# A change to a kernel

A Trainium2 kernel in Tile. Each change is traced through the code before it is run; then its result is given, and at the end why.

## The inputs

From the reference program:

~~~python
D_MODEL = 1024
BATCH = 1
SEQ = 2048
DEPTH = 1
N_MIXERS = 4
EPS = 1e-6
CONV_WIDTH = 31
HGRN_EXPAND = 128
HGRN_HEADS = D_MODEL // HGRN_EXPAND
HGRN_CHUNK = 64
POOL_WINDOWS = (2, 4, 8, 16)
POOL_GROUPS = len(POOL_WINDOWS)
POOL_DIM = D_MODEL // POOL_GROUPS
SB_HEADS = 16
SB_HEAD_DIM = D_MODEL // SB_HEADS
SB_BLOCK = 128
MOE_GROUPS = 4
MOE_EXPERTS_PER_GROUP = 8
MOE_EXPERTS = MOE_GROUPS * MOE_EXPERTS_PER_GROUP
MOE_TOP_K = 2
MOE_HIDDEN = D_MODEL // 2
MOE_BLOCK = 128
kernel_name = "hybrid_interleaved_conv_hgrn2_pool_stickbreak_hmoe"
_drawn_inputs = setup_inputs
def setup_inputs(seed: int = 0) -> dict:
    key = jax.random.key(seed)
    ks = iter(jax.random.split(key, 40))
    def nrm(shape, scale):
        return jax.random.normal(next(ks), shape, jnp.float32) * scale
    D = D_MODEL
    NA, NB, NC, ND = (_n_layers_of(m) for m in range(N_MIXERS))
    inv = D ** -0.5
    E, F = MOE_EXPERTS, MOE_HIDDEN
    return {
        "x": nrm((BATCH, SEQ, D), 1.0),
        "c": nrm((BATCH, D), 1.0),
        "ada_w": nrm((DEPTH, D, 6 * D), 0.5 * inv),
        "ada_b": nrm((DEPTH, 6 * D), 0.02),
        "norm_mix_g": 1.0 + nrm((DEPTH, D), 0.05),
        "norm_ffn_g": 1.0 + nrm((DEPTH, D), 0.05),
        "final_g": 1.0 + nrm((D,), 0.05),
        "conv_w_in": nrm((NA, D, 2 * D), inv),
        "conv_b_in": nrm((NA, 2 * D), 0.02),
        "conv_w_dw": nrm((NA, CONV_WIDTH, D), CONV_WIDTH ** -0.5),
        "conv_b_dw": nrm((NA, D), 0.02),
        "conv_ln_g": 1.0 + nrm((NA, D), 0.05),
        "conv_ln_b": nrm((NA, D), 0.02),
        "conv_w_out": nrm((NA, D, D), inv),
        "hgrn_w_in": nrm((NB, D, 4 * D), inv),
        "hgrn_lb_logits": nrm((DEPTH, D), 0.5),
        "hgrn_norm_g": 1.0 + nrm((NB, D), 0.05),
        "hgrn_w_out": nrm((NB, D, D), inv),
        "pool_w": nrm((NC, POOL_GROUPS, POOL_DIM, POOL_DIM), POOL_DIM ** -0.5),
        "pool_b": nrm((NC, D), 0.02),
        "pool_scale": 1.0 + nrm((NC, D), 0.1),
        "sb_w_qkv": nrm((ND, D, 3 * D), inv),
        "sb_w_out": nrm((ND, D, D), inv),
        "moe_w_rg": nrm((DEPTH, D, MOE_GROUPS), inv),
        "moe_b_rg": nrm((DEPTH, MOE_GROUPS), 0.01),
        "moe_w_re": nrm((DEPTH, D, E), inv),
        "moe_b_re": nrm((DEPTH, E), 0.01),
        "moe_w_gate": nrm((DEPTH, E, D, F), inv),
        "moe_w_up": nrm((DEPTH, E, D, F), inv),
        "moe_w_down": nrm((DEPTH, E, F, D), F ** -0.5),
    }
def setup_inputs(seed=0):
    import zlib
    import numpy as np
    out = dict(_drawn_inputs(seed))
    spreads = {}
    factors = {'ada_b': 2.886,
     'norm_mix_g': 4.592,
     'norm_ffn_g': 3.051,
     'conv_b_in': 8.0,
     'conv_b_dw': 7.935,
     'conv_ln_g': 4.365,
     'conv_ln_b': 8.0,
     'moe_b_rg': 8.0,
     'moe_b_re': 8.0}
    for name, (base, spread) in spreads.items():
        noise = np.random.default_rng([zlib.crc32(name.encode()), seed]).standard_normal(out[name].shape)
        drawn = base * np.exp(spread * noise) if base else spread * noise
        out[name] = __import__('jax').numpy.asarray(drawn.astype(out[name].dtype))
    for name, factor in factors.items():
        out[name] = (out[name] * factor).astype(out[name].dtype)
    return out
~~~

## The kernel

This version passes the check below. Parts that the changes do not touch are left out, as marked.

~~~python
import math
from contextlib import ExitStack
import concourse.bass as bass
import concourse.tile as tile
from concourse import mybir
from concourse._compat import with_exitstack
from concourse.bass import ds
F32 = mybir.dt.float32
F16 = mybir.dt.float16
F32R = mybir.dt.float32r
BF16 = mybir.dt.bfloat16
I32 = mybir.dt.int32
U32 = mybir.dt.uint32
AF = mybir.ActivationFunctionType
OP = mybir.AluOpType
AX = mybir.AxisListType
PSUM = bass.MemoryType.PSUM
DRAM = bass.MemoryType.DRAM
P = 128
T = 2048
D = 1024
KD = D // P
F = 512
KF = F // P
E = 32
OUT_ROWS = T + P
G = 4
EG = 8
NT = T // P
CH = 512
N = [512, 512, 512, 512]
NCH = len(N)
NS = NCH * KD
PIECES = [(c, 0, n) for c, n in enumerate(N)]
PIECES[-1:] = [(len(N) - 1, h * N[-1] // 2, N[-1] // 2) for h in range(2)]
T0 = [sum(N[:c]) for c in range(NCH)]
TPC = [n // P for n in N]
W = 31
HALO = W - 1
EPS = 1e-6
PROFILE = ([(3, 32), (3, 0), (2, 64), (2, 32), (2, 0), (1, 64), (1, 64)] + [(1, 32)] * 6 + [(1, 0)] * 9
           + [(0, 64)] * 8 + [(0, 32)] * 2)
EARLY = 2
EREST = PROFILE[0][1]
NEARLY = EARLY * 128 + EREST
NRB = T // P
NOV = T * 2 // P + E
def order():
    small = [p for p in range(E) if not PROFILE[p][0]]
    large = [p for p in range(E) if PROFILE[p][0] and p != LATE]
    steps, ahead = [], AHEAD
    def add(p, b):
        nonlocal ahead
        steps.append((p, b))
        rows = 128 if b >= 0 else PROFILE[p][1]
        ahead += {128: 17.0, 64: 11.5, 32: 6.5}[rows] - 3.0
    while large or small:
        p = None
        if large and (ahead <= 0 or not small or 0 in large):
            p = large.pop(0 if ahead <= LARGE or 0 in large or len(large) < 2 else -1)
        elif small:
            add(small[0], -1)
            ahead -= 17.5
            small.pop(0)
            continue
        n, r = PROFILE[p]
        for b in ([-1] if r else []) + [*range(n)]:
            if b > 0 and (p or b >= EARLY):
                while small and ahead > 0:
                    add(small.pop(0), -1)
                    ahead -= 17.5
            add(p, b)
        ahead -= 17.5
        if not p:
            ahead = AHEAD
    return steps + [(LATE, b) for b in range(PROFILE[LATE][0])]
LATE = 1
assert PROFILE[LATE][1] == 0
AHEAD, LARGE = 0.0, -5.0
ORDER = order()
RAWB, HLB = 5, 12
FIRSTL = 1
LASTU = 600
MOE_URGENT = 600
TAPS = [[(0, 18)] * 3 + [(2, 13)] * 5, [(2, 14)] * KD, [(1, 16)] * KD, [(2, 14)] * 5 + [(4, 7)] * 3]
MAXQ = max(q for t in TAPS for q, _ in t)
RW = CH + 4 * (MAXQ - 1)
WPB, WRB, UPB = 8, 1, 4
TMPB = {"nT": 1, "yo": 1, "acc2": 2, "prod": 3}
BANKS = {"po": 1, "pa": 1, "pg": 1, "tr": 2, "lg": 1, "acc": 1, "out": 1}
LAG_DW, LAG_LN, LAG_OUT = 1, 2, 3
DELAY = 2
AFT = (3, 4)
FIRST_AFTER = 2
URGENT = 1500
COLS = {}
_n = 0
for _name, _w in (("c", KD), ("adab", 48), ("gm", KD), ("gf", KD), ("b_in", 16), ("b_dw", KD),
                  ("ln_g", KD), ("ln_b", KD), ("w_dw", KD * W), ("w_pe", KD * 4 * MAXQ), ("w_r", KD * 36), ("prof", 3)):
    COLS[_name] = (_n, _n + _w)
    _n += _w
NCOLS = _n
class Ring:
    def __init__(s, pool, name, n, *a):
        s.pools, s.next = [pool(f"{name}{i}", 1, *a) for i in range(n)], 0
    def tile(s, shape, dt, name):
        s.next += 1
        return s.pools[(s.next - 1) % len(s.pools)].tile(shape, dt, tag="t", name=name)
@with_exitstack
def moe_kernel(ctx, tc, x, cols, ada, fing, w_in, w_out, b_r, wgu, wd, out):
    nc = tc.nc
    V, S, Q = nc.vector, nc.scalar, nc.gpsimd
    const = ctx.enter_context(tc.tile_pool(name="const", bufs=1, reuse_waits="tile"))
    dram = ctx.enter_context(tc.tile_pool(name="dram", bufs=1, space=DRAM))
    x2acc = dram.tile([T + P, D], F32, name="x2acc")
    x1n_d = dram.tile([T, D], F32, name="x1n_d")
    wi_d = dram.tile([2, KD, 2, P, 4 * 256], F32, name="wi_d")
    wo_d = dram.tile([2, KD, P, D], F32, name="wo_d")
    g2_d = dram.tile([1, D], F32, name="g2_d")
    u_d = dram.tile([KD, P, HALO + T], F32, name="u_d")
    tab_d = dram.tile([E * P * NRB, 3], I32, name="tab_d")
    ov_d = dram.tile([NOV, 3], I32, name="ov_d")
    tabv = tab_d[:].rearrange("(e o b) c -> e o b c", o=P, b=NRB)
    p1 = ExitStack()
    def ct(shape, dt=F32, name=None):
        return const.tile(shape, dt, name=name)
# ... lines 127 to 129 left out
    def col(name):
        a, b = COLS[name]
        return colt[:, a:b]
# ... lines 133 to 178 left out
    def pool(name, bufs=1, stack=None, **kw):
        return (stack or p1).enter_context(tc.tile_pool(name=name, bufs=bufs, reuse_waits="tile", **kw))
# ... lines 181 to 192 left out
    zp = pool("zp", KD)
    right = ExitStack()
    wr = pool("wr", WRB, right, side="right")
    rp = pool("rp", 1, right, side="right")
    up = pool("up", UPB, right, side="right")
    last_bank = ExitStack()
    ps = {tag: pool("ps_" + tag, n, space=PSUM, **({"stack": last_bank, "side": "right"} if tag == "out" else {}))
          for tag, n in BANKS.items()}
    wr2 = c1.tile([P, KD, 64], F32, name="wr2")
    two = c1.tile([P, 36], F32, name="two")
    V.tensor_tensor(two[:], ident[:, :36], ident[:, 64:100], op=OP.add)
    halo = c0.tile([P, KD, HALO], F32, name="halo")
    V.memset(halo[:], 0.0)
    ent = c2.tile([P, NT, 2, 3], I32, name="ent")
    Q.iota(ent[:].rearrange("p i q c -> p i (q c)"), pattern=[[P, NT], [0, 6]], base=0, channel_multiplier=1)
    ini = c0.tile([P, NRB, 3], I32, name="ini")
    V.memset(ini[:].bitcast(F32), 0.0)
    Q.iota(ini[:, :, 1], pattern=[[0, NRB]], base=T, channel_multiplier=1)
    ebase = c2.tile([P, E], F32, name="ebase")
    V.tensor_scalar(ebase[:], iota_row[:, :E], float(P * NRB), None, op0=OP.mult)
    euler = c2.tile([P, 4 * (G + 1)], F32, name="euler")
    V.memset(euler[:], math.e)
    def urgent(offset=URGENT):
        return tc.high_priority(offset=offset)
    def group(name, slot):
        return grp[slot].tile([P, 4, D], F32, tag="grp", name=name)
    def bank(tag, name):
        return ps[tag].tile([P, 512], F32, tag=tag, name=name)
    def tmp(tag, name, shape=(P, 512), dt=F32):
        return sp[tag].tile(list(shape), dt, tag=tag, name=name)
    def raw(name, early):
        pool, tag = (zp, "zz") if early else (wr, name)
        return pool.tile([P, D], F32, tag=tag, name=name)
    def rsqrt(dst, src, n, scale, tag="ms"):
        m = sm.tile([P, 4], F32, tag=tag, name="ms")
        V.tensor_scalar(m[:, :n], src, scale, EPS, op0=OP.mult, op1=OP.add)
        Q.tensor_tensor(dst, m[:, :n], mhalf[:, :n], op=OP.pow)
    ca32 = c0.tile([P, KD, 32], F32, name="ca32")
    V.tensor_copy(ca32[:], ca[:, :, None].to_broadcast([P, KD, 32]))
    def mod_block(b, early, banks=("out", "out")):
        with urgent():
            if banks[0] == "po":
                r = wp.tile([P, D], F32, tag="w", name="adar")
            else:
                r = raw("adar", early)
            nc.sync.dma_start(r[:], ada[b])
            pb = bank(banks[0], "modps")
# ... lines 240 to 249 left out
    def prep_load(c):
        xs = group("xs", c == 1)
        t0 = T0[c] // P
        if c == 1:
            with tc.issue_after(u_stores[2].ins):
                nc.sync.dma_start(xs[:, :TPC[c], :], x[T0[c]:T0[c] + N[c], :].rearrange("(i p) d -> p i d", p=P))
        elif c == 0:
            for i in range(TPC[c]):
                nc.sync.dma_start(xs[:, i, :], x[(t0 + i) * P:(t0 + i + 1) * P, :])
        else:
            nc.sync.dma_start(xs[:, :TPC[c], :], x[T0[c]:T0[c] + N[c], :].rearrange("(i p) d -> p i d", p=P))
        return xs
    def prep_norm(c, xs):
        with urgent():
            ss = sm.tile([P, 4], F32, tag="ss", name="ss")
            rs = sm.tile([P, 4], F32, tag="rs", name="rs")
            for i in range(TPC[c]):
                junk = tmp("nT", "junk", (P, D), BF16)
                S.activation(junk[:], xs[:, i, :], AF.Square, accum_out=ss[:, i:i + 1])
            rsqrt(rs[:, :TPC[c]], ss[:, :TPC[c]], TPC[c], 1.0 / D)
            for i in range(TPC[c]):
                S.activation(xs[:, i, :], xs[:, i, :], AF.Copy, scale=rs[:, i:i + 1])
    def parts(a):
        return a.rearrange("p (i q) -> p i q", q=P)
    def split(v, h, l):
        S.activation(h, v, AF.Copy)
        V.tensor_tensor(l, v, h.bitcast(F32), op=OP.subtract)
    def prep_tr(c, xs, k):
        with urgent():
            n = N[c]
            pb = bank("tr", "xT")
            for i in range(TPC[c]):
                nc.tensor.transpose(pb[:, i * P:(i + 1) * P], xs[:, i, k * P:(k + 1) * P], ident[:])
            h = hp[f"hh{k}"].tile([P, CH], F32R, name="hh", tag="h")
            l = hp[f"hl{k}"].tile([P, CH], F32R, name="hl", tag="h")
            v = xs[:, :TPC[c], k * P:(k + 1) * P]
            S.activation(v, parts(pb[:, :n]), AF.Identity, bias=modc[:, k:k + 1], scale=A1[:, k:k + 1])
            split(v, parts(h[:, :n]), parts(l[:, :n]))
            hT[k] = (h, l)
    def w_unit(c, src, dst, priority=1500):
        with urgent(priority):
            h = wp.tile([P, D], F32R, tag="w", name="wh")
            l = wp.tile([P, D], F32R, tag="w", name="wl")
            if c == 0:
                r = raw("wraw", src.tensor.name == w_in.tensor.name)
                nc.sync.dma_start(r[:], src)
                S.activation(h[:], r[:], AF.Copy)
                V.tensor_tensor(l[:], r[:], h[:].bitcast(F32), op=OP.subtract)
# ... lines 298 to 303 left out
    def gemm(po, w, xx, n):
        for k in range(KD):
            xh, xl = xx[k]
            wh, wl = (w[m][:, k * P:(k + 1) * P] if len(w) == 2 else w[2 * m + k // 4][:, k % 4 * P:(k % 4 + 1) * P]
                      for m in range(2))
            nc.tensor.matmul(po[:, :n], wh, xh[:, :n], start=(k == 0), stop=False)
            nc.tensor.matmul(po[:, :n], wh, xl[:, :n], start=False, stop=False)
            nc.tensor.matmul(po[:, :n], wl, xh[:, :n], start=False, stop=(k == KD - 1))
    def w_last(j):
        if j < KD // 2:
            return w_unit(NCH - 1, None, (wo_d[0, j], wo_d[1, j]), 1)
        w = []
        for m, tag in enumerate(("hh", "hl")):
            for h in range(2):
                t = hp[f"{tag}{2 * j + h - KD}"].tile([P, CH], F32R, name="wlast", tag="h")
                nc.sync.dma_start(t[:].bitcast(F32), wo_d[m, j][:, h * 512:(h + 1) * 512])
                w.append(t)
        return w
    u_stores = {}
    def conv_in(c, j):
        n = N[c]
        u = up.tile([P, HALO + CH], F32, tag="u", name="u")
        uv = u[:, HALO:HALO + n]
        pg = bank("pg", "pg")
        gemm(pg, w_unit(c, w_in[j, 1], (wi_d[0, j, 1], wi_d[1, j, 1])), hT, n)
        with urgent():
            V.tensor_copy(u[:, :HALO], halo[:, j, :])
            S.activation(uv, pg[:, :n], AF.Tanh, bias=bh[:, 8 + j:9 + j], scale=0.5)
        pa = bank("pa", "pa")
        gemm(pa, w_unit(c, w_in[j, 0], (wi_d[0, j, 0], wi_d[1, j, 0])), hT, n)
# ... lines 334 to 340 left out
    d32 = sm.tile([P, 32], F32, tag="d32", name="d32", bufs=1)
# ... lines 342 to 347 left out
    def pe_taps(c, j, acc):
        n = N[c]
        nq = TAPS[c][j][0]
        rw = n + 4 * (nq - 1)
        if c * KD + j == NS - 1:
            last = group("R", 0)[:].rearrange("p i d -> p (i d)")
            R = last[:, 4 * (D - RW):].rearrange("p (g w) -> p g w", g=4)
            Wd = last[:, 4 * (D - RW) - 128 * MAXQ:4 * (D - RW)].rearrange("p (q c) -> p q c", c=32)
        else:
            R = rp.tile([P, 4, RW], F32, tag="R", name="R")
            Wd = wdp.tile(shw, F32, tag="Wd", name="Wd")
        wj = col("w_pe")[:, j * 4 * MAXQ:(j + 1) * 4 * MAXQ]
        with urgent():
            Q.tensor_tensor(Wd[:, :, :], d32[:, None, :].to_broadcast(shw), wj[:, :, None].to_broadcast(shw), op=OP.mult)
            for s in range(4):
                rows[c * KD + j] = nc.sync.dma_start(R[32 * s:32 * s + 32, :, :rw],
                                  u_d[j][:, T0[c] + s:T0[c] + s + rw].rearrange("(g c) w -> c g w", g=4))
        for q in range(nq):
            for g in range(4):
# ... lines 367 to 369 left out
    def dw(c, j, u):
# ... lines 371 to 373 left out
        if TAPS[c][j][0]:
            acc = bank("pg" if c * KD + j == NS - 1 else "acc", "acc")
            pe_taps(c, j, acc)
        t0 = 4 * TAPS[c][j][0]
# ... lines 378 to 389 left out
        y = yp.tile([P, 512], F32, tag="y", name="y")
# ... lines 391 to 400 left out
    def shared(c, kind, make):
        if (c, kind) not in kept:
            kept[c, kind] = make()
        return kept[c, kind]
    kept = {}
    def layer_norm(c, o, n, ys):
        with urgent():
            i0, ni = o // P, n // P
            mv = sm.tile([P, 4, 2], F32, tag="mv", name="mv")
            t = shared(c, "t", lambda: group("t", 0))
            for i in range(i0, i0 + ni):
                st = sm.tile([P, 2, 6], F32, tag="st", name="st")
# ... lines 413 to 421 left out
                rstd = sm.tile([P, 1], F32, tag="rstd", name="rstd")
                nmr = sm.tile([P, 1], F32, tag="nmr", name="nmr")
# ... lines 424 to 427 left out
            for k in range(KD):
# ... lines 429 to 431 left out
                zz = shared(c, f"z{k}", lambda: zp.tile([P, 2, CH], F32R, tag="zz", name="zz"))
                z[k] = (zz[:, 0, o:o + n], zz[:, 1, o:o + n])
                v = t[:, i0:i0 + ni, k * P:(k + 1) * P]
                S.activation(v, parts(pb[:, :n]), AF.Silu, bias=col("ln_b")[:, k:k + 1], scale=col("ln_g")[:, k:k + 1])
                split(v, *(parts(a) for a in z[k]))
            return z
    def conv_out_load(c, o, n):
        if (c, o, n) == PIECES[-2]:
            xr = xq.tile([P, n // P, D], F32, name="xr")[:]
        else:
            xr = group("xr", 1)[:, :n // P, :]
        for i in range(n // P):
            nc.sync.dma_start(xr[:, i, :], x[T0[c] + o + i * P:T0[c] + o + (i + 1) * P, :])
        return xr, bank("lg" if o == 0 else "acc", "lg")
    def conv_out(c, o, n, j, z, xr, lg):
# ... lines 447 to 450 left out
        with urgent():
# ... lines 452 to 457 left out
            V.tensor_tensor(xv, pb[:, :n].rearrange("p (i d) -> p i d", d=P), xv, op=OP.add)
            pb = bank("pg" if end else "out", "nT")
            for i in range(n // P):
                nc.tensor.transpose(pb[:, i * P:(i + 1) * P], xr[:, i, j * P:(j + 1) * P], ident[:])
# ... lines 462 to 466 left out
    def finish(c, o, n, xr, lg):
# ... lines 468 to 470 left out
        ss = sm.tile([P, 4], F32, tag="ss", name="ss2")
        rs = sm.tile([P, 4], F32, tag="rs", name="rs2")
# ... lines 473 to 479 left out
        L = sm.tile([P, 4, 36], F32, tag="L", name="L")
# ... lines 481 to 489 left out
    def router_bank(c, o):
        return "acc" if c == NCH - 2 else "tr" if (c, o) == PIECES[-2][:2] else "out"
    def first_max(dst, src, mx, n, w):
        shp = [P, n, w]
        V.tensor_tensor(dst, src, mx[:, :, None].to_broadcast(shp), op=OP.is_equal)
        V.tensor_tensor(dst, dst, desc[:, None, EG - w:].to_broadcast(shp), op=OP.mult)
        m = sm.tile([P, 4], F32, tag="fm", name="fm")
        V.tensor_reduce(m[:, :n], dst, axis=AX.X, op=OP.max)
        V.tensor_tensor(dst, dst, m[:, :n, None].to_broadcast(shp), op=OP.is_equal)
    def routing(c, o, nt, L):
        n = nt // P
        L = L[:, :n, :]
        def st(shape, name, dt=F32):
            return rt4.tile(shape, dt, name=name, tag=name) if n == 4 else sm.tile(shape, dt, tag=name + "2", name=name, bufs=1)
# ... lines 504 to 519 left out
        M = st([P, 2, n, E], "M", BF16)
# ... lines 521 to 527 left out
    def routing_end(c, o, n, L, st, vals, M, Ms):
# ... lines 529 to 531 left out
        for i in range(n):
            sl = slice(i * E, (i + 1) * E)
            nc.tensor.matmul(pk[:, sl], upper[:], Ms[:, i, :], start=True, stop=False)
            cp = sm.tile([P, E], BF16, tag="cp", name="cp")
# ... lines 536 to 563 left out
        for i in range(n):
            for q in range(2):
                d = Q.indirect_dma_start(out=tab_d[:, :], out_offset=bass.IndirectOffsetOnAxis(ap=hi[:, q, i:i + 1].bitcast(U32), axis=0),
                                         in_=ent[:, i0 + i, q, :], in_offset=None).ins
                end = len(writes) == 2 * n - 1
                for w in writes:
                    if end:
                        tc.add_manual_dep(d, w.name, sync, reason="all of the table's entries")
                    else:
                        tc.declare_no_dep(d, w.name, reason="other places of the table")
                if writes and not end:
                    tc.add_manual_dep(d, table_end[0].name, sync, reason="the table as it was")
# ... lines 576 to 578 left out
    def first_expert():
        with urgent():
            pc = bank("acc", "pcs")
            nc.tensor.matmul(pc[:, :E], ones_bf[:], Cpre[:], start=True, stop=True)
            k = sm.tile([P, 2, E], F32, tag="fk", name="fk", bufs=1)
            V.scalar_tensor_tensor(k[:, 0], pc[:, :E], float(E), iota_row[:, :E], op0=OP.mult, op1=OP.subtract)
            V.tensor_reduce(e0[:, 0:1], k[:, 0], axis=AX.X, op=OP.max)
            V.tensor_scalar(oh0[:], k[:, 0], e0[:, 0:1], None, op0=OP.is_equal)
            V.tensor_tensor(k[:, 1], oh0[:], iota_row[:, :E], op=OP.mult)
            V.tensor_reduce(e0[:, 1:2], k[:, 1], axis=AX.X, op=OP.add)
            V.tensor_copy(E0[:], e0[0:1, 1:2])
    def first_rows():
        with urgent():
            pc = bank("acc", "pcs")
            nc.tensor.matmul(pc[:, :E], ones_bf[:], Cpre[:], start=True, stop=True)
            k = sm.tile([P, 2, E], F32, tag="fk", name="fk", bufs=1)
            V.tensor_tensor(k[:, 0], oh0[:], pc[:, :E], op=OP.mult)
            V.tensor_reduce(e0[:, 0:1], k[:, 0], axis=AX.X, op=OP.add)
            d = sm.tile([P, 1 + EARLY], F32, tag="fd", name="fd", bufs=1)
# ... lines 598 to 602 left out
            ft = ep.tile([P, EARLY, 3], I32, name="fte")
            nc.sync.dma_start(ft[:], tabv[ds(e, 1), :, 0:EARLY, :].rearrange("e o b c -> (e o) b c"))
            rt = ep.tile([P, 3], I32, name="rte")
            small_rows(rt, e, EARLY, EREST)
            for b in range(-1, EARLY):
                m = P // EREST if b < 0 else 1
                t = rt if b < 0 else ft[:, b, :]
                xg = ep.tile([P, D // m], F32, name=f"xge{b + 1}")
# ... lines 611 to 617 left out
    def small_rows(rt, e, b, rest):
        m = P // rest
        for g in range(m):
            nc.sync.dma_start(rt[g * rest:(g + 1) * rest, :], tabv[ds(e, 1), 0:rest, b, :].rearrange("e o c -> (e o) c"))
        V.tensor_scalar(rt[:, 0:2], rt[:, 0:2], float(m), pgrp[m][:], op0=OP.mult, op1=OP.add)
    wrv = col("w_r").rearrange("p (k n) -> p k n", k=KD)
    def mod_A2():
        V.scalar_tensor_tensor(A2[:], modc[:, 32:40], 1.0, col("gf"), op0=OP.add, op1=OP.mult)
        V.memset(wr2[:], 0.0)
        V.tensor_tensor(wr2[:, :, :36], wrv, A2[:, :, None].to_broadcast([P, KD, 36]), op=OP.mult)
    def mod_end():
        pc = bank("out", "pc")
        row = sm.tile([1, 2, 36], F32, tag="brt", name="brt", bufs=1)
        nc.sync.dma_start(row[:, 0], b_r)
        for k in range(KD):
            nc.tensor.matmul(pc[:1, :36], modc[:, 24 + k:25 + k], wrv[:, k, :], start=(k == 0), stop=(k == KD - 1))
        V.tensor_tensor(row[:, 1], pc[:1, :36], row[:, 0], op=OP.add)
        pc = bank("out", "pcb")
        nc.tensor.matmul(pc[:, :36], ones_f[0:1, :], row[:, 1], start=True, stop=True)
        V.tensor_copy(cst[:], pc[:, :36])
    def mod_g2():
        pb = bank("out", "g2t")
        nc.tensor.transpose(pb[:KD, :P], modc[:, 40:48], ident[:])
        g2 = sm.tile([KD, P], F32, tag="g2r", name="g2r", bufs=1)
        V.tensor_copy(g2[:], pb[:KD, :P])
        nc.scalar.dma_start(g2_d[:].rearrange("o (k p) -> (o k) p", p=P), g2[:])
        zt = tmp("yo", "zt")
        V.memset(zt[:], 0.0)
        for h in range(2):
            nc.scalar.dma_start(x2acc[T:T + P, h * 512:(h + 1) * 512], zt[:])
            nc.scalar.dma_start(out[T:T + P, h * 512:(h + 1) * 512], zt[:])
# ... lines 649 to 657 left out
    mods = list(range(16, 24)) + list(range(32, 40)) + list(range(24, 32)) + list(range(40, 48))
    us, ys, zs, outs, ends = {}, {}, {}, {}, []
    done = 0
    def begin(piece):
        c, o, n = piece
        zs[piece] = layer_norm(c, o, n, [ys[c * KD + k] for k in range(KD)])
        outs[piece] = conv_out_load(c, o, n)
    def part(piece, j):
        conv_out(*piece, j, zs[piece], *outs[piece])
        if j == KD - 1:
            return routing(*piece, finish(*piece, *outs[piece]))
    for s in range(NS + LAG_OUT):
        c, j = divmod(s, KD)
        if s < NS:
            us[s] = conv_in(c, j)
            if c + 1 < NCH:
                if j == 4:
                    xs = prep_load(c + 1)
                    if c == 0:
                        with tc.issue_after(u_stores[4].ins):
                            table_end[0] = nc.sync.dma_start(tab_d[:].rearrange("(e o b) c -> o e (b c)", o=P, b=NRB),
                                              ini[:].rearrange("p b c -> p (b c)")[:, None, :].to_broadcast([P, E, NRB * 3])).ins
                if j == 5:
                    prep_norm(c + 1, xs)
# ... lines 682 to 691 left out
        if 1 <= co < NCH:
            ends.append((s + DELAY, part(PIECES[co - 1], jo)))
        while ends and (ends[0][0] <= s or s == NS + LAG_OUT - 1):
            f = ends.pop(0)[1]
            if f:
# ... lines 697 to 700 left out
        for _ in range(2 if s < KD else 1 if s >= LAG_OUT + KD - 1 else 0):
            if mods:
                mod_block(mods.pop(0), s < KD)
                if not mods:
                    mod_g2()
        if s == KD:
# ... lines 707 to 711 left out
    ep = ctx.enter_context(tc.tile_pool(name="ep", bufs=1, side="right", reuse_waits="tile"))
    xq = pool("xq", side="right")
    with tc.issue_after(rows[NS - 2].ins), tc.issue_after(rows[NS - 1].ins):
        wlast = [w_last(j) for j in range(KD)]
    g2t = {m: ep.tile([P, D // m], F32, name=f"g2t{m}") for m in (1, 2, 4)}
# ... lines 717 to 729 left out
    n_ovt = ct([1, 1], I32, name="n_ovt")
    p2 = ExitStack()
    tb = p2.enter_context(tc.tile_pool(name="tb", bufs=1, reuse_waits="tile"))
    def tt(shape, name, dt=F32):
        return tb.tile(shape, dt, name=name)
    used = [0]
    def pst(shape, name):
        used[0] += shape[1]
        return spare[:shape[0], used[0] - shape[1]:used[0]]
    io = iota_row[:E, :E]
    with tc.high_priority(offset=URGENT):
# ... lines 741 to 756 left out
        PM = tt([E, E], "PM")
# ... lines 758 to 777 left out
    po = pst([E, 1], "povs")
    nc.tensor.matmul(po, upper[:E, :E], novb[:], start=True, stop=True)
    V.tensor_copy(nov[:, 1:2], po)
    V.tensor_tensor(nov[:, 2:3], nov[:, 0:1], nov[:, 1:2], op=OP.add)
    ov = tt([E, 3 * NOV + 1], "ov")
    iv = iota_row[:E, :NOV]
    mk = tt([E, NOV], "mk")
    ib = tt([E, NOV], "ib")
    V.tensor_scalar(mk[:], iv, nov[:, 1:2], None, op0=OP.is_ge)
    V.scalar_tensor_tensor(mk[:], iv, nov[:, 2:3], mk[:], op0=OP.is_lt, op1=OP.mult)
    V.tensor_scalar(ov[:, :NOV], mk[:], ce[:, 1:2], None, op0=OP.mult)
    V.tensor_scalar(ib[:], iv, nov[:, 1:2], nfull, op0=OP.subtract, op1=OP.add)
    V.tensor_tensor(ov[:, NOV:2 * NOV], ib[:], mk[:], op=OP.mult)
    V.tensor_scalar(ib[:], iv, nov[:, 1:2], rest, op0=OP.is_equal, op1=OP.mult)
    V.tensor_tensor(ov[:, 2 * NOV:3 * NOV], ib[:], mk[:], op=OP.mult)
    V.tensor_copy(ov[:, 3 * NOV:], nov[:, 0:1])
    pv = pst([1, 3 * NOV + 1], "pov")
    nc.tensor.matmul(pv, ones_f[:, 0:1], ov[:], start=True, stop=True)
    ovi = tt([1, 3 * NOV], "ovi", I32)
    V.tensor_copy(ovi[:], pv[:, :3 * NOV])
    V.tensor_copy(n_ovt[:], pv[:, 3 * NOV:])
    Q.dma_start(ov_d[:].rearrange("(o n) c -> o c n", o=1), ovi[:].rearrange("p (c n) -> p c n", c=3),
                allow_slow_non_contiguous=True)
    p2.close()
    last_bank.close()
    p3 = ExitStack()
    xg = Ring(pool, "xg", 3, p3)
    xg.next = 1
    xr = pool("xr", 1, p3)
    xp = pool("xp", 2, p3)
    xt = pool("xt", 2, p3)
    rw = pool("rw", RAWB, p3)
    hl = [pool(f"wx{n}", 1, p3) for n in range(HLB)]
    ps_g = p3.enter_context(tc.tile_pool(name="ps_g", bufs=3, space=PSUM, reuse_waits="tile"))
    ps_x = p3.enter_context(tc.tile_pool(name="ps_x", bufs=3, space=PSUM, reuse_waits="tile"))
    ps_d = p3.enter_context(tc.tile_pool(name="ps_d", bufs=2, space=PSUM, reuse_waits="tile"))
    es, tix = {0: first}, {}
    loads, scattered = [], []
    def number(p):
        if p not in es:
            with tc.issue_after(loads[-1].ins):
                es[p] = nc.sync.value_load(Ei[0:1, p:p + 1], min_val=0, max_val=E - 1)
        return es[p]
    def load_table(p):
        nf, rest = PROFILE[p]
        ft = rt = None
        if nf:
            ft = xr.tile([P, 4, 3], I32, tag="ft", name="ft", bufs=4)
            if p:
                nc.sync.dma_start(ft[:, :nf, :], tabv[ds(number(p), 1), :, 0:nf, :].rearrange("e o b c -> (e o) b c"))
            else:
                for b in range(EARLY, nf):
                    for o, c, n in ((0, b, EREST), (P - EREST, b + 1, 0)):
                        nc.sync.dma_start(ft[o:o + (P - EREST if n else EREST), b, :],
                                          tabv[ds(number(p), 1), n:(P if n else EREST), c, :].rearrange("e o c -> (e o) c"))
        if p and rest:
            rt = xr.tile([P, 3], I32, tag="rt", name="rt", bufs=4)
            small_rows(rt, number(p), nf, rest)
        tix[p] = ft, rt
    def load_expert(p, tiles=range(6)):
        e = number(p)
        raws, parts = ws.setdefault(p, ([], []))
        for n in tiles:
            src, o = (wgu, n * 2048) if n < 4 else (wd, (n - 4) * 2048)
            r = rw.tile([P, 2048], F32, tag="raw", name="wraw")
            with tc.high_priority(offset=0 if len(ws) > 1 else 3 * URGENT):
                loads.append(nc.sync.dma_start(r[:], src[ds(e, 1), :, o:o + 2048].rearrange("o p n -> (o p) n")))
            raws.append((r,))
            if p is not None and PROFILE[p][0]:
                h = hl[2 * n].tile([P, 2048], F32R, tag="hl", name="wh")
                l = hl[2 * n + 1].tile([P, 2048], F32R, tag="hl", name="wl")
                for q in range(2):
                    o = slice(q * 1024, (q + 1) * 1024)
                    S.activation(h[:, o], r[:, o], AF.Copy)
                    (Q if len(ws) == 1 and n % 3 == 2 else V).tensor_tensor(l[:, o], r[:, o], h[:, o].bitcast(F32), op=OP.subtract)
                parts.append((h, l))
    class Step:
        def __init__(s, p, b, m, split=None):
            s.p, s.b, s.m, s.split = p, b, m, m == 1 if split is None else split
            s.w = P // m
            s.n = D // m
        def entry(s, t):
            s.gi, s.si, s.gate = (t[:, q:q + 1].bitcast(F32 if q == 2 else U32) for q in range(3))
        def gather(s):
            if s.p == 0 and s.b in early:
                t, s.xg = early[s.b]
                s.entry(t)
                return
            if s.p not in tix:
                load_table(s.p)
            ft, rt = tix[s.p]
            t = ft[:, s.b, :] if s.split else rt
            s.entry(t)
            s.fetch()
        def fetch(s):
            s.xg = xg.tile([P, D], F32, name="xg")
            Q.indirect_dma_start(out=s.xg[:, :s.n], out_offset=None, in_=x1n_d[:].rearrange("t (m n) -> (t m) n", m=s.m),
                                 in_offset=bass.IndirectOffsetOnAxis(ap=s.gi, axis=0))
        def x_tr(s):
            m, nk = s.m, KD // s.m
            s.xh = xt.tile([P, KD, P], F32R if s.split else F32, tag="xh", name="xh")
            if s.split:
                s.xl = xt.tile([P, KD, P], F32R, tag="xl", name="xl")
            for k0 in range(0, nk, 4):
                nq = min(4, nk)
                ps = ps_x.tile([P, 4, P], F32, tag="x", name="psx")
                for q in range(nq):
                    nc.tensor.transpose(ps[:, q, :], s.xg[:, (k0 + q) * P:(k0 + q + 1) * P], ident[:])
                sl = slice(k0, k0 + nq)
                if m == 1:
                    for q in range(nq):
                        k = k0 + q
                        S.activation(ps[:, q, :], ps[:, q, :], AF.Identity, bias=modc[:, 24 + k:25 + k],
                                     scale=A2[:, k:k + 1])
                else:
                    v = ps[:, :nq, :].rearrange("p q (g t) -> p q g t", g=m)
                    shp = [P, nq, m, s.w]
                    def pk(a):
                        return a.rearrange("p (g q) -> p q g", g=m)[:, :, :, None].to_broadcast(shp)
                    V.tensor_tensor(v, v, pk(A2[:]), op=OP.mult)
                    dst = s.xh[:, sl, :].rearrange("p q (g t) -> p q g t", g=m)
                    V.tensor_tensor(dst, v, pk(modc[:, 24:32]), op=OP.add)
                if m == 1:
                    S.activation(s.xh[:, sl, :], ps[:, :nq, :], AF.Copy)
                if s.split:
                    V.tensor_tensor(s.xl[:, sl, :], ps[:, :nq, :], s.xh[:, sl, :].bitcast(F32), op=OP.subtract)
        def products(s, outs, parts, ws, k, nk, first, last):
            m, w, n = s.m, s.w, s.n
            per = nk // m
            q, g = k % per, k // per
            st = [t[:, q, g * w:(g + 1) * w] for t in parts]
            pairs = [(0, 0), (1, 0), (0, 1)] if s.split else [(0, 0)]
            for x, y in pairs:
                a, z = first and (x, y) == (0, 0), last and (x, y) == pairs[-1]
                for o in range(max(2, m)):
                    c = n if m > 1 else 512
                    mv = ws[y][:, (k % 2) * D + o * c:(k % 2) * D + (o + 1) * c]
                    if m == 1:
                        nc.tensor.matmul(outs[o][:], st[x], mv, start=a, stop=z)
                    else:
                        nc.tensor.matmul(outs[0][o * w:(o + 1) * w, :n], st[x], mv, start=a, stop=z,
                                         tile_position=(0, o * w))
        def gate_up(s, ks):
            if 0 in ks:
                s.pg = [ps_g.tile([P, 512], F32, tag="g", name="pg") for _ in range(2 if s.m == 1 else 1)]
            parts = (s.xh, s.xl) if s.split else (s.xh,)
            for k in ks:
                s.products(s.pg, parts, ws[s.p][s.split][k // 2], k, KD, k == 0, k == KD - 1)
        def act(s):
            s.hid = xp.tile([P, F], F32, tag="sg", name="sg")
            w = min(2, 4 // s.m)
            for i, ps in enumerate(s.pg):
                v = ps[:, :w * 256].rearrange("p (q a n) -> p q a n", a=2, n=P)
                o = s.hid[:, i * 256:i * 256 + w * P].rearrange("p (q n) -> p q n", n=P)
                S.activation(o, v[:, :, 0, :], AF.Silu)
                V.scalar_tensor_tensor(o, v[:, :, 1, :], s.gate, o, op0=OP.mult, op1=OP.mult)
        def hid_tr(s):
            nk = KF // s.m
            ps = ps_x.tile([P, KF, P], F32, tag="x", name="psh")
            for q in range(nk):
                nc.tensor.transpose(ps[:, q, :], s.hid[:, q * P:(q + 1) * P], ident[:])
            s.hh = xp.tile([P, KF, P], F32R if s.split else F32, tag="hh", name="hidh")
            S.activation(s.hh[:, :nk, :], ps[:, :nk, :], AF.Copy)
            if s.split:
                s.hlo = xp.tile([P, KF, P], F32R, tag="hlo", name="hidl")
                V.tensor_tensor(s.hlo[:, :nk, :], ps[:, :nk, :], s.hh[:, :nk, :].bitcast(F32), op=OP.subtract)
        def down(s):
            ys = xp.tile([P, D], F32, tag="ys", name="ys")
            n = min(512, s.n)
            outs = [ps_d.tile([P, 512], F32, tag="d", name="pd") for _ in range(2 if s.m == 1 else 1)]
            parts = (s.hh, s.hlo) if s.split else (s.hh,)
            for k in range(KF):
                s.products(outs, parts, ws[s.p][s.split][4 + k // 2], k, KF, k == 0, k == KF - 1)
            with tc.high_priority(offset=MOE_URGENT):
                for i, ps in enumerate(outs):
                    sl = slice(i * n, (i + 1) * n)
                    V.tensor_tensor(ys[:, sl], ps[:, :n], g2t[s.m][:, sl], op=OP.mult)
            s.ys = ys
            if s.p != LATE:
                Q.indirect_dma_start(out=x2acc[:].rearrange("t (m n) -> (t m) n", m=s.m),
                                     out_offset=bass.IndirectOffsetOnAxis(ap=s.si, axis=0),
                                     in_=ys[:, :s.n], in_offset=None, compute_op=OP.add)
        def norm(s):
            xa = xg.tile([P, D], F32, name="xa")
            at = bass.IndirectOffsetOnAxis(ap=s.si, axis=0)
            Q.indirect_dma_start(out=xa[:], out_offset=None, in_=x2acc[:, :], in_offset=at)
            V.tensor_tensor(s.ys[:], s.ys[:], xa[:], op=OP.add)
            final(xa[:], s.ys[:])
            d = Q.indirect_dma_start(out=out[:, :], out_offset=at, in_=xa[:], in_offset=None)
            for o in scattered:
                tc.declare_no_dep(d.ins, o.ins.name, reason="other rows")
            scattered.append(d)
    steps = []
    for p, b in ORDER:
        steps.append(Step(p, b, 1 if b >= 0 else P // PROFILE[p][1]))
    ws = {}
    def start(s):
        if s.p not in ws:
            load_expert(s.p)
        with tc.high_priority(offset=MOE_URGENT):
            s.x_tr()
    def ahead(n):
        if n < len(steps):
            with tc.high_priority(offset=MOE_URGENT):
                steps[n].gather()
    def further_blocks():
        n_ov = nc.values_load(n_ovt[0:1, 0:1], min_val=0, max_val=NOV)
        with tc.For_i(0, n_ov, 1) as i:
            et = xr.tile([1, 3], I32, tag="et", name="et", bufs=1)
            nc.sync.dma_start(et[:], ov_d[ds(i, 1), :])
            thr = xr.tile([P, 1], I32, tag="thr", name="thr", bufs=1)
            nc.sync.dma_start(thr[:], ov_d[ds(i, 1), 2:3].to_broadcast([P, 1]))
            e = nc.sync.value_load(et[0:1, 0:1], min_val=0, max_val=E - 1)
            eb = nc.sync.value_load(et[0:1, 1:2], min_val=0, max_val=NRB - 1)
            ix = xr.tile([P, 3], I32, tag="ix", name="ix", bufs=1)
            nc.sync.dma_start(ix[:], tabv[ds(e, 1), :, ds(eb, 1), :].rearrange("e o b c -> (e o) (b c)"))
            on = xr.tile([P, 3], F32, tag="on", name="on", bufs=1)
            V.tensor_scalar(on[:, 2:3], pcol[:], float(T), None, op0=OP.add)
            V.tensor_copy(on[:, 0:1], thr[:])
            V.tensor_tensor(on[:, 0:1], pcol[:], on[:, 0:1], op=OP.is_ge)
            V.tensor_copy(on[:, 1:2], ix[:, 1:2])
            V.tensor_scalar(on[:, 1:2], on[:, 1:2], on[:, 2:3], on[:, 0:1], op0=OP.subtract, op1=OP.mult)
            V.tensor_tensor(on[:, 1:2], on[:, 1:2], on[:, 2:3], op=OP.add)
            V.tensor_copy(ix[:, 1:2], on[:, 1:2])
            V.tensor_tensor(ix[:, 2:3].bitcast(F32), ix[:, 2:3].bitcast(F32), on[:, 0:1], op=OP.mult)
            es[None] = e
            s = Step(None, 0, 1, False)
            s.entry(ix)
            s.fetch()
            s.x_tr()
            load_expert(None)
            s.gate_up(range(KD))
            s.act()
            s.hid_tr()
            s.down()
    def final(dst, src):
        ss = xr.tile([P, 1], F32, tag="ss", name="ss", bufs=4)
        S.activation(dst, src, AF.Square, accum_out=ss[:])
        V.tensor_scalar(ss[:], ss[:], 1.0 / D, EPS, op0=OP.mult, op1=OP.add)
        Q.tensor_tensor(ss[:], ss[:], mhalf[:, 0:1], op=OP.pow)
        V.scalar_tensor_tensor(dst, src, ss[:], fg[:], op0=OP.mult, op1=OP.mult)
    def final_norm():
        for i in range(NT):
            t = rw.tile([P, 2048], F32, tag="raw", name="ft")
            nc.sync.dma_start(t[:, :D], x2acc[i * P:(i + 1) * P, :])
            final(t[:, D:], t[:, :D])
            nc.scalar.dma_start(out[i * P:(i + 1) * P, :], t[:, D:])
    new = next(n for n, s in enumerate(steps) if s.p)
    ahead(0)
    ahead(1)
    start(steps[0])
    late = []
    for n in range(len(steps) + 1):
        s = steps[n] if n < len(steps) else None
        t = steps[n - 1] if n > 0 else None
        after = {AFT[0]: counts, AFT[1]: sorted_}
        if s:
            with tc.issue_after(after[2 * n].ins) if 2 * n in after else ExitStack():
                s.gate_up(range(0, 4))
        if t:
            with tc.high_priority(offset=MOE_URGENT):
                t.hid_tr()
        if s:
            with tc.issue_after(after[2 * n + 1].ins) if 2 * n + 1 in after else ExitStack():
                s.gate_up(range(4, 8))
            with tc.high_priority(offset=MOE_URGENT):
                s.act()
            if n + 1 == new:
                load_expert(steps[new].p, range(FIRSTL))
                ahead(new)
                load_expert(steps[new].p, range(FIRSTL, 6))
            if n + 2 != new:
                ahead(n + 2)
            if n + 1 < len(steps):
                start(steps[n + 1])
        if t:
            t.down()
            if t.p == LATE:
                late.append(t)
        if n == 8:
            fg = early[0][1]
            nc.sync.dma_start(fg[:], fing.to_broadcast([P, D]))
        if s and s.p == LATE and s.b == 0:
            further_blocks()
            final_norm()
        for q in late[:-1] if n < len(steps) else list(late):
            with tc.high_priority(offset=LASTU if q is late[-1] else 0):
                q.norm()
            late.remove(q)
    p3.close()
def host_layout(inputs):
    import numpy as np
    f = lambda n: np.asarray(inputs[n])
    c = np.ascontiguousarray
    def colv(v):
        return v.reshape(-1, P).T
    x = f("x").reshape(T, D)
    w_dw = f("conv_w_dw")[0].reshape(W, KD, P).transpose(2, 1, 0).reshape(P, KD * W)
    w_pe = f("conv_w_dw")[0][:4 * MAXQ].reshape(MAXQ, 4, KD, 4, 32).transpose(1, 4, 2, 3, 0).reshape(P, KD * 4 * MAXQ)
    w_r = np.concatenate([f("moe_w_rg")[0], f("moe_w_re")[0]], axis=1)
    w_r = w_r.reshape(KD, P, 36).transpose(1, 0, 2).reshape(P, KD * 36)
    prof = np.zeros((P, 3), np.float32)
    for p, (n, r) in enumerate(PROFILE):
        prof[p] = (n, n * P + r, r)
    cols = np.concatenate([
        colv(f("c")[0]), colv(f("ada_b")[0]), colv(f("norm_mix_g")[0]), colv(f("norm_ffn_g")[0]),
        colv(f("conv_b_in")[0]), colv(f("conv_b_dw")[0]), colv(f("conv_ln_g")[0]), colv(f("conv_ln_b")[0]),
        w_dw, w_pe, w_r, prof], axis=1)
    return {
        "x": c(x),
        "cols": c(cols),
        "ada": c(f("ada_w")[0].reshape(KD, P, 48, P).transpose(2, 1, 0, 3).reshape(48, P, KD * P)),
        "fing": c(f("final_g").reshape(1, D)),
        "w_in": c(f("conv_w_in")[0].reshape(KD, P, 2, KD, P).transpose(3, 2, 1, 0, 4).reshape(KD, 2, P, KD * P)),
        "w_out": c(f("conv_w_out")[0].reshape(KD, P, KD, P).transpose(2, 1, 0, 3).reshape(KD, P, KD * P)),
        "b_r": c(np.concatenate([f("moe_b_rg")[0], f("moe_b_re")[0]]).reshape(1, 36)),
        "wgu": c(np.stack([f("moe_w_gate")[0].reshape(E, KD, P, KF, P), f("moe_w_up")[0].reshape(E, KD, P, KF, P)], axis=4)
                 .transpose(0, 2, 1, 3, 4, 5).reshape(E, P, KD * 2 * F)),
        "wd": c(f("moe_w_down")[0].reshape(E, KF, P, D).transpose(0, 2, 1, 3).reshape(E, P, KF * D)),
    }
_INS = ["x", "cols", "ada", "fing", "w_in", "w_out", "b_r", "wgu", "wd"]
def kernel(**inputs):
    import numpy as np
    import concourse.bacc as bacc
# ... lines 1102 to 1105 left out
    for name in _INS:
        a = host[name]
        arrays[f"in_{name}"] = a
        args.append(nc.dram_tensor(f"in_{name}", a.shape, mybir.dt.from_np(a.dtype), kind="ExternalInput").ap())
    out = nc.dram_tensor("out_0", (OUT_ROWS, D), F32, kind="ExternalOutput").ap()
# ... lines 1111 to 1115 left out
~~~

## The check

Each version is built for the chip and then run in the instruction-level simulator with its race detector on. The run must end, and the outputs must be finite and agree with the reference within bounds. A version can fail by a data race, a semaphore race, a deadlock, NaN or inf, wrong values, a read of memory that it has not written, or a refusal by the build. The simulator fills memory that was never written with NaN and refuses most reads of bytes that still belong to an earlier tile. Tile gives a tile its slot at its first write; tiles of one tag take their slots in the order in which the code first writes them, while other ready work may be reordered; a deadlock over slots is found when the kernel is built.

## Change 1, to the kernel above

~~~diff
--- before.py
+++ after.py
@@ -81,6 +81,7 @@
 RAWB, HLB = 5, 12
 FIRSTL = 1
 LASTU = 600
+LOOPN, LOOPL = len(ORDER) - 5, 2
 MOE_URGENT = 600
 TAPS = [[(0, 18)] * 3 + [(2, 13)] * 5, [(2, 14)] * KD, [(1, 16)] * KD, [(2, 14)] * 5 + [(4, 7)] * 3]
 MAXQ = max(q for t in TAPS for q, _ in t)
@@ -815,7 +816,7 @@
     loads, scattered = [], []
     def number(p):
         if p not in es:
-            with tc.issue_after(loads[-1].ins):
+            with tc.issue_after(loads[-1].ins) if loads else ExitStack():
                 es[p] = nc.sync.value_load(Ei[0:1, p:p + 1], min_val=0, max_val=E - 1)
         return es[p]
     def load_table(p):
@@ -917,12 +918,16 @@
                     else:
                         nc.tensor.matmul(outs[0][o * w:(o + 1) * w, :n], st[x], mv, start=a, stop=z,
                                          tile_position=(0, o * w))
-        def gate_up(s, ks):
+        def weights(s, n):
+            return ws[s.p][s.split][n]
+        def gate_up(s, ks, weights=None):
             if 0 in ks:
                 s.pg = [ps_g.tile([P, 512], F32, tag="g", name="pg") for _ in range(2 if s.m == 1 else 1)]
             parts = (s.xh, s.xl) if s.split else (s.xh,)
             for k in ks:
-                s.products(s.pg, parts, ws[s.p][s.split][k // 2], k, KD, k == 0, k == KD - 1)
+                if k % 2 == 0:
+                    w = (weights or s.weights)(k // 2)
+                s.products(s.pg, parts, w, k, KD, k == 0, k == KD - 1)
         def act(s):
             s.hid = xp.tile([P, F], F32, tag="sg", name="sg")
             w = min(2, 4 // s.m)
@@ -941,13 +946,15 @@
             if s.split:
                 s.hlo = xp.tile([P, KF, P], F32R, tag="hlo", name="hidl")
                 V.tensor_tensor(s.hlo[:, :nk, :], ps[:, :nk, :], s.hh[:, :nk, :].bitcast(F32), op=OP.subtract)
-        def down(s):
+        def down(s, weights=None):
             ys = xp.tile([P, D], F32, tag="ys", name="ys")
             n = min(512, s.n)
             outs = [ps_d.tile([P, 512], F32, tag="d", name="pd") for _ in range(2 if s.m == 1 else 1)]
             parts = (s.hh, s.hlo) if s.split else (s.hh,)
             for k in range(KF):
-                s.products(outs, parts, ws[s.p][s.split][4 + k // 2], k, KF, k == 0, k == KF - 1)
+                if k % 2 == 0:
+                    w = (weights or s.weights)(4 + k // 2)
+                s.products(outs, parts, w, k, KF, k == 0, k == KF - 1)
             with tc.high_priority(offset=MOE_URGENT):
                 for i, ps in enumerate(outs):
                     sl = slice(i * n, (i + 1) * n)
@@ -1000,16 +1007,19 @@
             V.tensor_tensor(on[:, 1:2], on[:, 1:2], on[:, 2:3], op=OP.add)
             V.tensor_copy(ix[:, 1:2], on[:, 1:2])
             V.tensor_tensor(ix[:, 2:3].bitcast(F32), ix[:, 2:3].bitcast(F32), on[:, 0:1], op=OP.mult)
-            es[None] = e
             s = Step(None, 0, 1, False)
             s.entry(ix)
             s.fetch()
             s.x_tr()
-            load_expert(None)
-            s.gate_up(range(KD))
+            r = rw.tile([P, 2048], F32, tag="raw", name="wraw")
+            def load(n):
+                src, o = (wgu, n * 2048) if n < 4 else (wd, (n - 4) * 2048)
+                nc.sync.dma_start(r[:], src[ds(e, 1), :, o:o + 2048].rearrange("o p n -> (o p) n"))
+                return r,
+            s.gate_up(range(KD), load)
             s.act()
             s.hid_tr()
-            s.down()
+            s.down(load)
     def final(dst, src):
         ss = xr.tile([P, 1], F32, tag="ss", name="ss", bufs=4)
         S.activation(dst, src, AF.Square, accum_out=ss[:])
@@ -1048,6 +1058,12 @@
                 load_expert(steps[new].p, range(FIRSTL, 6))
             if n + 2 != new:
                 ahead(n + 2)
+            if n == LOOPN:
+                if steps[n + 1].p not in ws:
+                    load_expert(steps[n + 1].p, range(LOOPL))
+                further_blocks()
+                loads.clear()
+                load_expert(steps[n + 1].p, range(LOOPL, 6))
             if n + 1 < len(steps):
                 start(steps[n + 1])
         if t:
@@ -1058,7 +1074,6 @@
             fg = early[0][1]
             nc.sync.dma_start(fg[:], fing.to_broadcast([P, D]))
         if s and s.p == LATE and s.b == 0:
-            further_blocks()
             final_norm()
         for q in late[:-1] if n < len(steps) else list(late):
             with tc.high_priority(offset=LASTU if q is late[-1] else 0):
~~~

### Trace

1. The hunks, in order.
- `LOOPN, LOOPL = len(ORDER) - 5, 2`: two constants.
- `number`: the `issue_after` is dropped when `loads` is empty.
- `weights`/`gate_up`: the weight tile is fetched through a callback at even `k`.
- `down`: the same, with index `4 + k // 2`.
- `further_blocks`: one `rw` tile of tag `raw`, refilled six times by `load(n)`, replaces the six tiles of `load_expert(None)`.
- Main loop: at `n == LOOPN` the `For_i` runs, between two `load_expert` calls. It touches `ws`, `loads`, `rw`, `xr`, `xp`, `xt`, `xg`, `ps_g`, `ps_x`, `ps_d`.
- The call of `further_blocks()` before `final_norm()` is removed.

2. The length of `ORDER`. Positions 0 to 6 give 4, 3, 3, 3, 2, 2, 2 steps, 19 in all. Positions 7 to 12 give 12, 13 to 21 give 9, and 22 to 31 give 10. The total is 50, so `LOOPN` = 45. `LATE` = 1 supplies steps 47, 48, 49. At n = 45: `t` = steps[44], `s` = steps[45], and steps[46] is the last step before `LATE`.

3. Which experts are steps 44 to 46? `order()` run by hand; a step adds 14, 8.5 or 3.5 to `ahead`.
- Expert 0: (0,-1), (0,0), (0,1) give 31.5. Small 22, 23, 24, 25 give 22.5, 13.5, 4.5, -4.5. (0,2) follows, then the reset to 0. 8 steps.
- `ahead` = 0 > `LARGE`: pop the last, 21: -3.5. Then 20: -7. 10 steps.
- Expert 2: 8.5 and 14 give 15.5; small 26, 27 give 6.5, -2.5; (2,1) 11.5; -6. 15 steps.
- Expert 3: -2.5, 11.5; small 28, 29 give 2.5, -6.5; 7.5; -10. 20 steps.
- Expert 4: 4, small 30 gives -10, 4, -13.5. 23 steps.
- Expert 5: -8.5. Expert 6: -3.5. 27 steps.
- 19: -7; 7: -7; 8, 9, 10, 11, 12 each leave -7. 28 + 12 = 40 steps.
- 13: -10.5; 14: -14; 15: -17.5; 16: -21; 17: -24.5; 18: -28. 46 steps, indices 40 to 45.
- `large` is empty; small 31 comes last, index 46. With `LATE`, 50 steps, as in step 2.

So steps[44] = (17,0), steps[45] = (18,0), both `m` = 1 and split. steps[46] = (31,-1), `m` = 4, not split, reading raw tiles directly.

4. The callback in the static steps. `range(0, 4)` and `range(4, 8)` both start at an even `k`, so `w` is set on the first trip. `k` = 1 reuses index 0, `k` = 7 index 3, as `k // 2` gave before. `down` gives 4, 4, 5, 5. The operands are unchanged.

5. `load(n)` into one tile. Trip `k` = 0 writes `r`, matmuls for `k` = 0 and 1 read it, and `load(1)` rewrites it. Tile tracks these accesses in trace order, so each refill waits for the earlier matmul readers. `return r,` is a one-element tuple, and `pairs = [(0, 0)]` reads only `ws[0]`. The DMA is float32 to float32 on `nc.sync`, no cast.

6. Slots of tag `raw`, `RAWB` = 5. Expert 18's six raw tiles are consumed by the splits into `hl`, written at n = 44. Those splits wait for expert 17's `hl` tiles: `hl[8..11]` are freed by `steps[44].down()`. Expert 18 was loaded in `start(steps[45])` at n = 44, and `t.down()` for steps[44] is written at n = 45, after the `LOOPN` block. This must be followed.

7. Order of the code around expert 18's load.
- n = 44: `s` = (17,0) `gate_up`, `act`; `start(steps[45])` calls `load_expert(18)`, which creates new tiles in `hl[0..11]`, each pool with one buffer. `t.down()` here is steps[43].
- n = 45: `steps[44].hid_tr()`, `gate_up` and `act` of (18,0), `ahead(47)`, then the loop, then `steps[44].down()`.
- `steps[44].down()` reads `ws[17][True][4]` and `[5]`, the tiles in `hl[8]` to `hl[11]`.
- Expert 18's splits for n = 4, 5, `S.activation(h[:, o], r[:, o], AF.Copy)` into `hl[8]`, are written before the loop. They need the single slot of `hl[8]`, which expert 17's tile holds until `steps[44].down()` has read it.

Before the change both sides lay in one straight-line region. The split written earlier could wait there for the `down` written later.

8. Does the loop separate the two? `tc.For_i` is a dynamic loop whose back edge drains and barriers all engines. The split stands in the block before it and `steps[44].down()` in the block after it. For the split to finish before the loop, the matmuls of `down` would have to run before the loop too. They are TensorE instructions written after a control-flow block that itself issues TensorE work. The split on `S` before the loop thus waits on work behind the loop, and the loop needs `S`: a cycle over `hl[8..11]`.

At the old position (n = 47, `s` = (1,0)) the call came after `t.down()`. Expert 1 had been loaded at n = 46 and `steps[45].down()` was also written at n = 46. No `hl` wait crossed the loop there.

9. A second cycle, inside the body. `steps[44].hid_tr()` wrote `hh` and `hlo` in `xp` (2 buffers) before the loop, read after it. The body takes the second `hh` slot, which is free. Tag `sg`: steps[45].hid is live across the loop, steps[44].hid is freed by its `hid_tr`, so one slot remains. `ps_g` tiles are freed by `act`. `xh` of steps[45] is freed by `gate_up`. These close.

`raw` is tighter. Expert 18's raw tiles 4 and 5 stay held while their splits are blocked; `LOOPL` = 2 adds two for expert 31, and the body adds one. 2 + 2 + 1 = 5, which fits. The raw count does not free `hl[8]`.

10. The `xg` ring of 3. `ahead(46)` at n = 44 and `ahead(47)` at n = 45 hold two pools, read by `x_tr` after the loop. The body's `fetch` takes the third, last used by steps[45] and freed by its `x_tr` at n = 44. The count fits exactly.

11. `number` after `loads.clear()`. Expert 31 is already in `es` from `ahead(46)`, and expert 1 from `ahead(47)`. No new `value_load` follows, and `load_expert(31, range(2, 6))` appends raw tiles at indices 2 to 5 in order.

12. `x2acc`. The loop's accumulate still precedes `final_norm()` at n = 47. The `down` scatters of steps 44 to 46 are written later, and Tile orders writes to the one DRAM tile.

13. Weighing. Steps 4, 5 and 9 to 12 close. Steps 7 and 8 leave a slot wait that crosses the loop: expert 18's down-weight splits come before it, and their slots are released by `steps[44].down()` after it. The raw count of exactly 5 suggests the builder may hold such splits back past the loop; the Trainium skill does not say. On the printed order the wait is a cycle on every schedule, and a deadlock over slots is found at build time. The forecast is a deadlock.

Verdict before the run: it deadlocks (chance of passing: 30 in 100).

### Result

The version passed the check.

## Why change 1 passed

A near version deadlocked:

~~~text
DeadlockException: Deadlock detected!
Tile wraw_11867 (needed by I-11797, BassTileLoopBlock from kernel.py::986) is waiting for a slot of tag 'raw' of pool 'rw' (bufs=5); only 2 of that tag's slots are held (by wraw_11645, wraw_11653), but this control-flow block can't start until as many are free as its body uses.
If the tiles on a line above must be live at the same time, raise bufs= for their tag or give some of them another tag.
  line 1114, in kernel: with tile.TileContext(nc, schedule_with_timeline_sim=True) as tc:
~~~

From that version to this one (the hunks that bear on the fault; 3 others are left out):

~~~diff
--- before.py
+++ after.py
@@ -82,5 +82,5 @@
 FIRSTL = 1
 LASTU = 600
-LOOPN = 25
+LOOPN, LOOPL = len(ORDER) - 5, 2
 MOE_URGENT = 600
 TAPS = [[(0, 18)] * 3 + [(2, 13)] * 5, [(2, 14)] * KD, [(1, 16)] * KD, [(2, 14)] * 5 + [(4, 7)] * 3]
@@ -1002,14 +1008,17 @@
             V.tensor_copy(ix[:, 1:2], on[:, 1:2])
             V.tensor_tensor(ix[:, 2:3].bitcast(F32), ix[:, 2:3].bitcast(F32), on[:, 0:1], op=OP.mult)
-            es[None] = e
             s = Step(None, 0, 1, False)
             s.entry(ix)
             s.fetch()
             s.x_tr()
-            load_expert(None)
-            s.gate_up(range(KD))
+            r = rw.tile([P, 2048], F32, tag="raw", name="wraw")
+            def load(n):
+                src, o = (wgu, n * 2048) if n < 4 else (wd, (n - 4) * 2048)
+                nc.sync.dma_start(r[:], src[ds(e, 1), :, o:o + 2048].rearrange("o p n -> (o p) n"))
+                return r,
+            s.gate_up(range(KD), load)
             s.act()
             s.hid_tr()
-            s.down()
+            s.down(load)
     def final(dst, src):
         ss = xr.tile([P, 1], F32, tag="ss", name="ss", bufs=4)
@@ -1050,4 +1059,10 @@
             if n + 2 != new:
                 ahead(n + 2)
+            if n == LOOPN:
+                if steps[n + 1].p not in ws:
+                    load_expert(steps[n + 1].p, range(LOOPL))
+                further_blocks()
+                loads.clear()
+                load_expert(steps[n + 1].p, range(LOOPL, 6))
             if n + 1 < len(steps):
                 start(steps[n + 1])
@@ -1059,7 +1074,4 @@
             fg = early[0][1]
             nc.sync.dma_start(fg[:], fing.to_broadcast([P, D]))
-        if n == LOOPN:
-            further_blocks()
-            loads.clear()
         if s and s.p == LATE and s.b == 0:
             final_norm()
~~~

The tightest place is the entry of `tc.For_i`. The near version's message gives the rule: the block cannot start until as many slots of a tag are free as its body uses. There the body called `load_expert(None)`, six `raw` tiles against `RAWB` = 5, with two slots held, likely by a static step's weights.

The change closes this by cutting what the body uses. `r = rw.tile([P, 2048], F32, tag="raw", name="wraw")` stands outside `load(n)`, so the body uses one slot, refilled six times. `load_expert(steps[n + 1].p, range(LOOPL))` puts two tiles of expert 31 before the loop; its matmuls read them after it, so both slots are held across the loop and count against the five.

Expert 18's last two raw tiles can also be held. Their splits need `hl[8]` to `hl[11]`, which `steps[44].down()` frees, and that call is written after the loop. The worst count is 2 + 2 + 1 = 5, which fits; `LOOPL` = 3 would give 6 (not run). The body touches no `hl` pool, since its step is not split and `load` has no split. Nothing before or inside the loop reads those two weight pairs: their reader is `steps[45].down()`, at n = 46. The build found a schedule, so the splits likely ran after the loop. The pass is a simulator result only.

On a chip. No chip run of this version is shown, and a pass in the simulator leaves that open.

The trace in hindsight. Step 8 went wrong: "The split on `S` before the loop thus waits on work behind the loop, and the loop needs `S`: a cycle over `hl[8..11]`." It assumed that an instruction written before `tc.For_i` must finish before it. The known order binds first writes within one tag; other ready work may move.

The code showed the way out. The body allocates no `hl` tile and reads none, and the only consumer of those splits is `steps[45].down()`, after the loop. Step 9's sum 2 + 2 + 1 = 5 already counted the two raw tiles as held across the loop, and step 13 noticed this, yet called the cycle certain "on every schedule".

Step 8's closing remark on the old position is true: no `hl` wait crossed the loop at n = 47. The old body, with six `raw` tiles from five slots, passed there; the near version failed because two slots were held at the loop's entry. The counts in steps 2, 3 and 10 hold.

To carry over. When a dynamic loop moves into a software pipeline, count per tag the slots held across it plus those the body uses, against `bufs`. A blocked write that precedes the loop in the code closes a cycle through the loop only if the body or something it needs depends on that tag, that result or a slot that the blocked write keeps held, or is ordered behind that write.
